# A change to a kernel

A Trainium2 kernel in Tile for eight cores. Each change is traced through the code before it is run; then its result is given, and at the end why.

## The inputs

From the reference program:

~~~python
D_MODEL = 1024
BATCH = 1
SEQ = 1024
DEPTH = 1
MEM_LEN = 256
DIFF_HEADS = 8
DIFF_HEAD_DIM = 64
DIFF_WIDTH = DIFF_HEADS * 2 * DIFF_HEAD_DIM
Q_BLOCK = 128
RET_HEADS = 4
RET_KEY_DIM = 128
RET_VAL_DIM = 256
RET_QK_WIDTH = RET_HEADS * RET_KEY_DIM
RET_WIDTH = RET_HEADS * RET_VAL_DIM
RET_CHUNK = 128
LRU_WIDTH = D_MODEL
LRU_BLOCKS = 8
LRU_BLOCK_W = LRU_WIDTH // LRU_BLOCKS
CONV_WIDTH = 4
LRU_C = 8.0
N_BRANCH = 3
XA_HEADS = 4
XA_HEAD_DIM = 128
XA_WIDTH = XA_HEADS * XA_HEAD_DIM
D_FF = 4 * D_MODEL
IN_WIDTHS = (DIFF_WIDTH, DIFF_WIDTH, DIFF_WIDTH, RET_QK_WIDTH, RET_QK_WIDTH, RET_WIDTH, RET_WIDTH, LRU_WIDTH, LRU_WIDTH, N_BRANCH * D_MODEL)
IN_COLS = 3 * DIFF_WIDTH + 2 * RET_QK_WIDTH + 2 * RET_WIDTH + 2 * LRU_WIDTH + N_BRANCH * D_MODEL
kernel_name = 'hybrid_diffattn_retention_rglru_gated'
~~~

The reference program's inputs, by name, type and shape, before any split over the cores:

~~~text
x: bfloat16 [1, 1024, 1024]
mem: bfloat16 [1, 256, 1024]
norm_mix: bfloat16 [1, 1024]
w_in: bfloat16 [1, 1024, 11264]
diff_lq1: bfloat16 [1, 64]
diff_lk1: bfloat16 [1, 64]
diff_lq2: bfloat16 [1, 64]
diff_lk2: bfloat16 [1, 64]
diff_subln: bfloat16 [1, 128]
lru_conv_w: bfloat16 [1, 4, 1, 1024]
lru_conv_b: bfloat16 [1, 1024]
lru_wa: bfloat16 [1, 8, 128, 128]
lru_ba: bfloat16 [1, 1024]
lru_wx: bfloat16 [1, 8, 128, 128]
lru_bx: bfloat16 [1, 1024]
lru_lambda: bfloat16 [1, 1024]
w_branch: bfloat16 [1, 3, 1024, 1024]
w_out: bfloat16 [1, 1024, 1024]
norm_xattn: bfloat16 [1, 1024]
norm_mem: bfloat16 [1, 1024]
xa_wq: bfloat16 [1, 1024, 512]
xa_wkv: bfloat16 [1, 1024, 1024]
xa_wo: bfloat16 [1, 512, 1024]
norm_mlp: bfloat16 [1, 1024]
mlp_w1: bfloat16 [1, 1024, 4096]
mlp_w2: bfloat16 [1, 4096, 1024]
norm_final: bfloat16 [1024]
~~~

## The kernel

This version passes the check below.

~~~python
from contextlib import ExitStack
import numpy as np
import concourse.bass as bass
import concourse.tile as tile
from concourse import mybir
from concourse.libnrt import PhysicalAddress, get_dma_mask_from_physical, logical_to_physical_core_id
from concourse.kernels.custom_comms.mesh import (
    tile_mesh_allgather_device,
    tile_mesh_alltoall_device,
)
BF = mybir.dt.bfloat16
HF = mybir.dt.float16
F32 = mybir.dt.float32
ACT = mybir.ActivationFunctionType
ALU = mybir.AluOpType
AX = mybir.AxisListType
ALL = ("core_a", "core_b", "hbm")
GROUPS = [list(range(8))]
S = 1024
D = 1024
KT = 8
P = 128
def input_shard_spec():
    return {
        "lru_conv_w": (None, None, None, ALL),
        "lru_conv_b": (None, ALL),
        "lru_wa": (None, ALL, None, None),
        "lru_wx": (None, ALL, None, None),
        "lru_ba": (None, ALL),
        "lru_bx": (None, ALL),
        "lru_lambda": (None, ALL),
        "xa_wkv": (None, None, ALL),
    }
def _tables():
    f = np.float32
    pos = np.arange(S, dtype=f)
    lin = np.linspace(0.0, 1.0, 64, dtype=f)
    angle = np.repeat((f(1.0) / np.power(f(10000.0), lin)).astype(f), 2)
    phase = (angle[:, None] * pos[None, :]).astype(f)
    cos, sin = np.cos(phase), np.sin(phase)
    rot = np.zeros((P, P), f)
    for i in range(64):
        rot[2 * i + 1, 2 * i] = -1.0
        rot[2 * i, 2 * i + 1] = 1.0
    ident = np.eye(P, dtype=f)
    r = np.arange(P)
    neg = np.where(r[None, :] > r[:, None], f(-30000.0), f(0.0)).astype(f)
    ia = np.zeros((P, 2, P), f)
    ma = np.zeros((P, 2, P), f)
    for h in range(2):
        for b in range(2):
            ia[b * 64:(b + 1) * 64, h, :] = ident[h * 64:(h + 1) * 64, :]
            ma[b * 64:(b + 1) * 64, h, :] = neg[h * 64:(h + 1) * 64, :]
    keep = (r[:, None] <= r[None, :]).astype(f)
    big = np.concatenate([cos, sin], axis=1)
    small = np.concatenate([ident, rot, ia.reshape(P, 256), ma.reshape(P, 256), keep], axis=1)
    logg = np.log(1.0 - np.exp2(-5.0 - np.arange(4, dtype=np.float64)))
    hv = np.zeros((8 * P, 8), f)
    for c in range(8):
        lg = logg[c // 2]
        m = np.arange(P)
        hv[c * P:(c + 1) * P, 0] = np.exp(-(m + 1) * lg) * 128.0 ** -0.5
        hv[c * P:(c + 1) * P, 1] = 4.0 * 1e-5 * np.exp(-2.0 * (m + 1) * lg)
        hv[c * P:(c + 1) * P, 2] = np.exp(128.0 * lg)
        hv[c * P:(c + 1) * P, 3] = np.exp((127 - m) * lg) * 128.0 ** -0.5
        hv[c * P:(c + 1) * P, 4:8] = (c % 2) * np.exp(128.0 * np.arange(4) * lg)
    return big.astype(np.float16), small.astype(np.float16), hv
def kernel(tc: tile.TileContext, ins: dict, outs: list) -> None:
    nc = tc.nc
    v, a, pe, gp, sp = nc.vector, nc.scalar, nc.tensor, nc.gpsimd, nc.sync
    out = outs[0]
    big_np, small_np, hv_np = _tables()
    big_t = nc.inline_tensor(big_np, name="tab_big")
    small_t = nc.inline_tensor(small_np, name="tab_small")
    hv_t = nc.inline_tensor(hv_np, name="tab_hv")
    pid = nc.partition_id()
    par = pid % 2
    x_in, w_in = ins["x"], ins["w_in"]
    with (
        tc.sbuf_pool(name="const", bufs=1) as cp,
        tc.sbuf_pool(name="keep", bufs=1) as kp,
        tc.sbuf_pool(name="wts", bufs=1) as wp,
        tc.psum_pool(name="ps", bufs=1) as pp,
    ):
        p1 = ExitStack()
        ap = p1.enter_context(tc.sbuf_pool(name="p1", bufs=1))
        tp = ap
        ep = p1.enter_context(tc.sbuf_pool(name="early", bufs=1))
        def bank(dt=F32, shape=(P, 512)):
            return pp.tile(list(shape), dt, tag="m", bufs=4, name="m")
        wblk = {}
        base = dict(dq=0, dk=1024, dv=2048, rq=3072, rk=3584, rv0=4096, rv1=4096 + P, rg0=5120, rg1=5120 + P, lx=6144, ly=7168, g0=8192, g1=9216, g2=10240)
        def load_block(n):
            wblk[n] = ep.tile([P, KT, P], BF, tag="wblk", bufs=7, name="wblk")
            if n in ("rq", "rk"):
                off = (pid // 2) * P + base[n]
            elif n[:2] in ("rv", "rg"):
                off = (pid // 2) * (2 * P) + base[n]
            else:
                off = pid * P + base[n]
            src = w_in[0, :, bass.ds(off, P)].rearrange("(k p) c -> p k c", p=P)
            sp.dma_start(out=wblk[n][:], in_=src)
        small = cp.tile([P, 896], HF, name="small")
        ident = small[:, 0:128]
        rotm = small[:, 128:256]
        ia = small[:, 256:512].rearrange("p (h c) -> p h c", h=2)
        ma = small[:, 512:768].rearrange("p (h c) -> p h c", h=2)
        keep = small[:, 768:896]
        big = cp.tile([P, 2, 512], HF, name="big")
        hv = cp.tile([P, 8], F32, name="hv")
        ex = cp.tile([P, 1], F32, name="ex")
        v.memset(ex[:], -0.5)
        def rsq(o, i):
            gp.tensor_tensor(o, i, ex[:].to_broadcast(list(i.shape)), ALU.pow)
        vmix = cp.tile([8, P], BF, name="vmix")
        NR = 33
        vec = cp.tile([NR, P], BF, name="vec")
        xts = []
        def load_x(t):
            xr = tp.tile([P, D], BF, tag="w2k", bufs=8, name="xt")
            sp.dma_start(out=xr[:], in_=x_in[0, t * P:(t + 1) * P, :])
            xts.append(xr)
        load_x(0)
        load_x(1)
        sp.dma_start(out=small[:, 0:128], in_=small_t[:, 0:128])
        sp.dma_start(out=vmix[:], in_=ins["norm_mix"][0, :].rearrange("(k p) -> k p", p=P))
        load_x(2)
        load_x(3)
        load_block("lx")
        load_x(4)
        load_x(5)
        load_block("dq")
        load_x(6)
        load_x(7)
        for i, n in enumerate(["norm_xattn", "norm_mem", "norm_mlp"]):
            sp.dma_start(out=vec[8 * i:8 * i + 8, :], in_=ins[n][0, :].rearrange("(k p) -> k p", p=P))
        sp.dma_start(out=vec[24:28, :], in_=ins["lru_conv_w"][0, :, 0, :])
        for i, n in enumerate(["lru_conv_b", "lru_ba", "lru_bx", "lru_lambda", "diff_subln"]):
            sp.dma_start(out=vec[28 + i:29 + i, :], in_=ins[n][0:1, :])
        load_block("dk")
        wax = ap.tile([P, 2, P], BF, name="wax")
        sp.dma_start(out=wax[:, 0], in_=ins["lru_wa"][0, 0, :, :])
        sp.dma_start(out=wax[:, 1], in_=ins["lru_wx"][0, 0, :, :])
        load_block("dv")
        sp.dma_start(out=small[:, 128:896], in_=small_t[:, 128:896])
        lam4 = cp.tile([P, 4, 64], BF, name="lam4")
        for i, n in enumerate(["diff_lq1", "diff_lk1", "diff_lq2", "diff_lk2"]):
            sp.dma_start(out=lam4[:, i, :], in_=ins[n][0, :].partition_broadcast(P))
        for n in ("rv0", "rv1", "ly", "rk", "rq", "rg0"):
            load_block(n)
        sp.dma_start(out=big[:], in_=big_t[:, :].rearrange("p (h s) -> p h s", h=2)[:, :, bass.ds(par * 512, 512)])
        sp.dma_start(out=hv[:], in_=hv_t[bass.ds(pid * P, P), :])
        load_block("rg1")
        memts = []
        for t in range(2):
            m = tp.tile([P, D], BF, tag="w2k", bufs=8, name=f"memt{t}")
            sp.dma_start(out=m[:], in_=ins["mem"][0, t * P:(t + 1) * P, :])
            memts.append(m)
        wkv = ep.tile([P, KT, P], BF, tag="wblk", bufs=7, name="wkv")
        sp.dma_start(out=wkv[:], in_=ins["xa_wkv"][0, :, :].rearrange("(k p) c -> p k c", p=P))
        for n in ("g2", "g1", "g0"):
            load_block(n)
        x_own = kp.tile([P, D], BF, name="x_own")
        sp.dma_start(out=x_own[:], in_=x_in[0, bass.ds(pid * P, P), :])
        late = []
        def chunk():
            if late:
                return late[0].pop(0) if late[0] else wp.tile([P, KT, 512], BF, tag="chunk", bufs=10, name="chunk")
            return wp.tile([P, KT, 512], BF, tag="chunk", bufs=10, name="chunk")
        def load_cols(w2d, c0):
            t = chunk()
            src = w2d[:, c0:c0 + 512].rearrange("(k p) c -> p k c", p=P)
            for k in range(KT):
                sp.dma_start(out=t[:, k], in_=src[:, k])
            return t
        def load_rows(w2d, r0):
            t = chunk()
            tv = t[:].rearrange("p k c -> p (k c)").rearrange("p (k c) -> p k c", k=4)
            src = w2d[r0:r0 + 512, :].rearrange("(k p) c -> p k c", p=P)
            for h in range(2):
                sp.dma_start(out=tv[:, 2 * h:2 * h + 2], in_=src[:, 2 * h:2 * h + 2])
            return tv
        br_w = {}
        for b in (2, 1, 0):
            for hf in range(2):
                br_w[b, hf] = load_cols(ins["w_branch"][0, b], 512 * hf)
        out_w = [load_cols(ins["w_out"][0], 512 * hf) for hf in range(2)]
        identb = cp.tile([P, P], BF, name="identb")
        v.tensor_copy(identb[:], ident)
        gmix = cp.tile([P, KT], F32, name="gmix")
        vp = bank(BF, (P, 48))
        pe.transpose(out=vp[:, 0:8], in_=vmix[:], identity=identb[0:8, 0:8])
        v.tensor_copy(gmix[:], vp[:, 0:8])
        def norm_diag(tiles, tag):
            n = len(tiles)
            ss = tp.tile([P, n], F32, tag="ss", bufs=3, name="ss")
            for j, src in enumerate(tiles):
                junk = tp.tile([P, D], HF, tag="xn", bufs=2, name="xn")
                if j % 2 == 0:
                    a.activation(junk[:], src[:], ACT.Square, accum_out=ss[:, j:j + 1])
                else:
                    v.scalar_tensor_tensor(junk[:], src[:], 1.0, src[:], ALU.mult, ALU.mult, accum_out=ss[:, j:j + 1])
            rs = tp.tile([P, n], F32, tag="rs", bufs=3, name="rs")
            gp.tensor_scalar(rs[:], ss[:], 1.0 / D, 1e-6, ALU.mult, ALU.add)
            rsq(rs[:], rs[:])
            return diag(rs) if tag == "x" else rs
        def diag(rs):
            n = rs.shape[1]
            dgs = tp.tile([P, n, P], HF, tag="w1k", bufs=4, name="dgs")
            for j in range(n):
                v.tensor_scalar(dgs[:, j], ident, rs[:, j:j + 1], None, ALU.mult)
            return dgs
        hT = ep.tile([P, KT, S], HF, name="hT")
        def x_half(hf, dgs):
            sl = slice(hf * 512, (hf + 1) * 512)
            for k in range(KT):
                ps = bank(F32, (P, 4, P))
                for j in range(4):
                    pe.matmul(ps[:, j], lhsT=xts[4 * hf + j][:, k * P:(k + 1) * P], rhs=dgs[:, j], start=True, stop=True)
                if k % 2 == 0:
                    a.activation(hT[:, k, sl], ps[:], ACT.Copy, scale=gmix[:, k:k + 1])
                else:
                    v.tensor_scalar(hT[:, k, sl], ps[:], gmix[:, k:k + 1], None, ALU.mult)
        def proj_fm(n, hf):
            ps = bank()
            for k in range(KT):
                pe.matmul(ps[:], lhsT=wblk[n][:, k], rhs=hT[:, k, hf * 512:(hf + 1) * 512], start=(k == 0), stop=(k == KT - 1))
            return ps
        def proj_rm(n, g4):
            ps = bank(F32, (P, 4, P))
            for j in range(4):
                t = g4 * 4 + j
                for k in range(KT):
                    pe.matmul(ps[:, j], lhsT=hT[:, k, t * P:(t + 1) * P], rhs=wblk[n][:, k], start=(k == 0), stop=(k == KT - 1))
            return ps
        acopy = lambda o, i: a.copy(o, i)
        vcopy = lambda o, i: v.tensor_copy(o, i)
        H = [slice(0, 512), slice(512, 1024)]
        oT0 = ap.tile([P, 8, P], HF, name="oT0")
        split8 = lambda t: t.rearrange("p (r c) -> p r c", r=8)
        rT = {b: kp.tile([P, 8, P], HF, name=f"rT{b}") for b in range(3)}
        flat = lambda t: t.rearrange("p a b -> p (a b)")
        vT = cp.tile([P, NR], F32, name="vT")
        g_mem = vT[:, 8:16]
        sc = cp.tile([P, 12], F32, name="sc")
        dcw = cp.tile([P, 4, P], HF, name="dcw")
        lp = cp.tile([P, 2, 64], F32, name="lp")
        lm = cp.tile([P, 8], F32, name="lm")
        nlam = lm[:, 5:6]
        sub8 = cp.tile([P, 1], F32, name="sub8")
        def small_vectors():
            vp = bank(BF, (P, 48))
            pe.transpose(out=vp[:, 0:NR], in_=vec[:, :], identity=identb[0:NR, 0:NR])
            v.tensor_copy(vT[:], vp[:, 0:NR])
            lamv = vT[:, 31:32]
            v.tensor_scalar(sc[:, 0:1], lamv, -1.0, None, ALU.mult)
            v.tensor_tensor(sc[:, 1:2], lamv, sc[:, 0:1], ALU.min)
            a.activation(sc[:, 2:3], sc[:, 1:2], ACT.Exp)
            a.activation(sc[:, 3:4], sc[:, 2:3], ACT.Ln, bias=1.0)
            v.tensor_scalar(sc[:, 4:5], sc[:, 0:1], 0.0, None, ALU.max)
            v.tensor_tensor(sc[:, 5:6], sc[:, 4:5], sc[:, 3:4], ALU.add)
            v.tensor_scalar(sc[:, 6:7], sc[:, 5:6], 4.0, None, ALU.mult)
            v.tensor_scalar(sc[:, 7:8], sc[:, 5:6], -4.0, None, ALU.mult)
            v.tensor_scalar(sc[:, 8:10], vT[:, 29:31], 0.5, None, ALU.mult)
            for j in range(4):
                v.tensor_scalar(dcw[:, j], ident, vT[:, 24 + j:25 + j], None, ALU.mult)
            v.tensor_scalar(sub8[:], vT[:, 32:33], 0.8 * 128.0 ** 0.5, None, ALU.mult)
            v.tensor_tensor(lp[:], lam4[:, 0::2, :], lam4[:, 1::2, :], ALU.mult)
            v.tensor_reduce(lm[:, 0:2], lp[:], AX.X, ALU.add)
            a.activation(lm[:, 2:4], lm[:, 0:2], ACT.Exp)
            v.tensor_tensor(lm[:, 4:5], lm[:, 3:4], lm[:, 2:3], ALU.subtract)
            v.tensor_scalar(lm[:, 5:6], lm[:, 4:5], -0.2, None, ALU.add)
        lxp = ap.tile([P, S + 4], HF, tag="lxp", name="lxp")
        v.memset(lxp[:, 0:4], 0.0)
        xc = ap.tile([P, S], HF, tag="xc", name="xc")
        tr = ap.tile([P, S], F32, name="tr")
        ti = ap.tile([P, S], HF, tag="ti", name="ti")
        aa = ap.tile([P, S], F32, name="aa")
        m2 = ap.tile([P, S], F32, tag="a5", name="m2")
        ixc = ap.tile([P, S], HF, tag="a4", name="ixc")
        hh = ap.tile([P, S], HF, name="hh")
        m3 = ap.tile([P, S], HF, tag="rgt", name="m3")
        def lru_in(hf):
            v.tensor_copy(lxp[:, 4 + hf * 512:4 + (hf + 1) * 512], proj_fm("lx", hf)[:])
        def lru_conv(hf):
            ps = bank()
            for j in range(4):
                pe.matmul(ps[:], lhsT=dcw[:, j], rhs=lxp[:, 1 + j + hf * 512:1 + j + (hf + 1) * 512], start=(j == 0), stop=(j == 3))
            a.activation(xc[:, H[hf]], ps[:], ACT.Identity, bias=vT[:, 28:29])
        def lru_gates():
            for gi in range(2):
                for hf in range(2):
                    ps = bank()
                    pe.matmul(ps[:], lhsT=wax[:, gi], rhs=xc[:, H[hf]], start=True, stop=True)
                    a.activation((tr, ti)[gi][:, H[hf]], ps[:], ACT.Tanh, bias=sc[:, 8 + gi:9 + gi], scale=0.5)
            a.activation(aa[:], tr[:], ACT.Exp, bias=sc[:, 7:8], scale=sc[:, 7:8])
            a.activation(tr[:], tr[:], ACT.Tanh, bias=sc[:, 6:7], scale=sc[:, 6:7])
            v.scalar_tensor_tensor(ixc[:], ti[:], 1.0, xc[:], ALU.add, ALU.mult)
            v.tensor_tensor(m2[:], aa[:], aa[:], ALU.mult)
            v.scalar_tensor_tensor(m2[:], m2[:], 1.0, tr[:], ALU.add, ALU.mult)
            a.activation(m3[:], m2[:], ACT.Sqrt, scale=0.25)
            v.tensor_tensor(ixc[:], m3[:], ixc[:], ALU.mult)
            v.tensor_tensor_scan(hh[:], aa[:], ixc[:], 0.0, ALU.mult, ALU.add)
        def lru_y():
            pss = [proj_fm("ly", hf) for hf in range(2)]
            gy = ap.tile([P, S], HF, tag="lxp", name="gy")
            for hf in range(2):
                a.activation(gy[:, H[hf]], pss[hf][:], ACT.Gelu_apprx_tanh)
            v.tensor_tensor(gy[:], hh[:], gy[:], ALU.mult)
            tile_mesh_alltoall_device(tc, rT[2][:], split8(gy[:]), replica_groups=GROUPS)
        dq = ap.tile([P, S], HF, name="dq")
        dk = ap.tile([P, S], HF, name="dk")
        dv = ap.tile([P, 8, P], HF, name="dv")
        s0 = ap.tile([P, 8], F32, name="s0")
        att = {}
        def att_q(hf):
            a.activation(dq[:, H[hf]], proj_fm("dq", hf)[:], ACT.Copy, scale=0.125)
        def att_k(hf):
            v.tensor_copy(dk[:, H[hf]], proj_fm("dk", hf)[:])
        def att_v(g4):
            a.copy(dv[:, g4 * 4:g4 * 4 + 4], proj_rm("dv", g4)[:])
        def att_s(i):
            n = (i + 1) * P
            if i < 4:
                one = pp.tile([P, 2, 512], F32, tag="s", bufs=2, name="s")
                sps = [one[:, 0], one[:, 1]]
            else:
                sps = [pp.tile([P, 1024], F32, tag="s", bufs=2, name="s")[:] for _ in range(2)]
            for b0 in range(0, n, 512):
                b1 = min(b0 + 512, n)
                for c in range(2):
                    r0 = slice(64 * c, 64 * c + 64)
                    pe.matmul(sps[c][:, b0:b1], lhsT=dq[r0, i * P:(i + 1) * P], rhs=dk[r0, b0:b1], start=True, stop=b1 < n)
            for h in range(2):
                for c in range(2):
                    r0 = slice(64 * c, 64 * c + 64)
                    pe.matmul(sps[c][:, n - P:n], lhsT=ia[r0, h], rhs=ma[r0, h], start=False, stop=(h == 1))
            nm = tp.tile([P, 2], F32, tag="nm", bufs=4, name="nm")
            if i < 4:
                v.tensor_reduce(nm[:], one[:, :, 0:n], AX.X, ALU.max, negate=True)
            pr, sums = [], []
            for c in range(2):
                if i >= 4:
                    v.tensor_reduce(nm[:, c:c + 1], sps[c][:, 0:n], AX.X, ALU.max, negate=True)
                pb = tp.tile([P, 1024], HF, tag="w2k", bufs=8, name="pb")
                sm = s0[:, i:i + 1] if c == 0 else tp.tile([P, 1], F32, tag="sm", bufs=2, name="sm")[:]
                a.activation(pb[:, 0:n], sps[c][:, 0:n], ACT.Exp, bias=nm[:, c:c + 1], accum_out=sm)
                pr.append(pb)
                sums.append(sm)
            att[i] = pr, sums
        def att_d(i):
            pr, sums = att[i]
            rc = tp.tile([P, 2], F32, tag="rc", bufs=2, name="rc")
            v.reciprocal(rc[:, 0:1], sums[1])
            v.tensor_scalar(rc[:, 1:2], sums[0], rc[:, 0:1], nlam, ALU.mult, ALU.mult)
            dg = tp.tile([P, P], HF, tag="dg", bufs=2, name="dg")
            v.tensor_scalar(dg[:], ident, rc[:, 1:2], None, ALU.mult)
            att[i] = pr, dg
        def att_t(i):
            pr, dg = att[i]
            aT = tp.tile([P, 8, P], HF, tag="xn", bufs=2, name="aT")
            for b0 in range(0, i + 1, 4):
                b1 = min(b0 + 4, i + 1)
                ps = bank(F32, (P, 4, P))
                for kb in range(b0, b1):
                    pe.matmul(ps[:, kb - b0], lhsT=pr[0][:, kb * P:(kb + 1) * P], rhs=ident, start=True, stop=False)
                    pe.matmul(ps[:, kb - b0], lhsT=pr[1][:, kb * P:(kb + 1) * P], rhs=dg[:], start=False, stop=True)
                (acopy if b0 else vcopy)(aT[:, b0:b1], ps[:, 0:b1 - b0])
            att[i] = aT
        def att_o(i):
            g4, j4 = divmod(i, 4)
            if j4 == 0:
                att["po"] = pp.tile([P, 4, P], F32, tag="m", bufs=4, name="po")
            po, aT = att["po"], att[i]
            for kb in range(i + 1):
                pe.matmul(po[:, j4], lhsT=aT[:, kb], rhs=dv[:, kb], start=(kb == 0), stop=(kb == i))
            if j4 < 3:
                return
            ob = tp.tile([P, 4, P], F32, tag="f2k", bufs=2, name="ob")
            a.copy(ob[:], po[:])
            att["ob", g4] = ob
        def att_m(g4):
            ob = att["ob", g4]
            sq = tp.tile([P, 4, P], F32, tag="f2k", bufs=2, name="sq")
            st = tp.tile([P, 12], F32, tag="st", bufs=2, name="st")
            v.tensor_tensor(sq[:], ob[:], ob[:], ALU.mult)
            v.tensor_reduce(st[:, 0:4], sq[:], AX.X, ALU.add)
            sl = s0[:, g4 * 4:g4 * 4 + 4]
            v.scalar_tensor_tensor(st[:, 4:8], sl, 128.0 * 1e-5, sl, ALU.mult, ALU.mult)
            v.tensor_tensor(st[:, 8:12], st[:, 0:4], st[:, 4:8], ALU.add)
            rsq(st[:, 8:12], st[:, 8:12])
            att["n", g4] = ob, st
        def att_n(g4):
            ob, st = att["n", g4]
            on = tp.tile([P, 4, P], HF, tag="w1k", bufs=4, name="on")
            for j in range(4):
                v.tensor_scalar(on[:, j], ob[:, j], st[:, 8 + j:9 + j], None, ALU.mult)
            att["on", g4] = on
        def att_f(g4):
            on = att["on", g4]
            pt = bank(HF, (P, 4, P))
            for j in range(4):
                pe.transpose(out=pt[:, j], in_=on[:, j], identity=ident)
            a.activation(oT0[:, g4 * 4:g4 * 4 + 4], pt[:], ACT.Copy, scale=sub8[:])
            if g4 == 1:
                tile_mesh_alltoall_device(tc, rT[0][:], oT0[:], replica_groups=GROUPS)
        rv = ap.tile([P, 4, 2 * P], HF, name="rv")
        bst = ap.tile([P, 4, 6], F32, name="bst")
        ret = {}
        own = lambda k: hT[:, k, bass.ds(par * 512, 512)]
        def proj_own(n):
            ps = bank()
            for k in range(KT):
                pe.matmul(ps[:], lhsT=wblk[n][:, k], rhs=own(k), start=(k == 0), stop=(k == KT - 1))
            return ps
        def ret_qk(i):
            if not ret:
                ret["qk"] = ap.tile([P, 4, 512], HF, tag="tr", name="qk")
            acopy(ret["qk"][:, i], proj_own(("rq", "rk")[i])[:])
        def ret_v(g):
            ps = bank(F32, (P, 2, 2 * P))
            for j in range(2):
                for b in range(2):
                    for k in range(KT):
                        pe.matmul(ps[:, j, b * P:(b + 1) * P], lhsT=hT[:, k, bass.ds(par * 512 + (2 * g + j) * P, P)], rhs=wblk[f"rv{b}"][:, k], start=(k == 0), stop=(k == KT - 1))
            a.copy(rv[:, 2 * g:2 * g + 2], ps[:])
        def ret_rot(i):
            qk = ret["qk"]
            ps = bank()
            pe.matmul(ps[:], lhsT=rotm, rhs=qk[:, i], start=True, stop=True)
            t1 = tp.tile([P, 512], HF, tag="w1k", bufs=4, name="rt1")
            v.tensor_tensor(t1[:], ps[:], big[:, 1], ALU.mult)
            gp.tensor_tensor(qk[:, 2 + i], qk[:, i], big[:, 0], ALU.mult)
            v.tensor_tensor(qk[:, 2 + i], qk[:, 2 + i], t1[:], ALU.add)
        def ret_kt():
            ret["kc"] = kc = ap.tile([P, 4, P], HF, tag="a4", name="kc")
            pt = bank(HF, (P, 4, P))
            for n in range(4):
                pe.transpose(out=pt[:, n], in_=ret["qk"][:, 3, n * P:(n + 1) * P], identity=ident)
            a.activation(kc[:], pt[:], ACT.Copy, scale=hv[:, 3:4])
            ret["u"] = ap.tile([P, 4, 2 * P], F32, tag="a5", name="u")
        def ret_kv(g):
            kc, u = ret["kc"], ret["u"]
            ps = bank(F32, (P, 2, 2 * P))
            for j in range(2):
                pe.matmul(ps[:, j], lhsT=kc[:, 2 * g + j], rhs=rv[:, 2 * g + j], start=True, stop=True)
            if g == 0:
                v.tensor_copy(u[:, 1], ps[:, 0])
                v.scalar_tensor_tensor(u[:, 2], u[:, 1], hv[:, 2:3], ps[:, 1], ALU.mult, ALU.add)
                return
            us = ap.tile([P, 2 * P], BF, name="us")
            v.scalar_tensor_tensor(u[:, 3], u[:, 2], hv[:, 2:3], ps[:, 0], ALU.mult, ALU.add)
            v.scalar_tensor_tensor(us[:], u[:, 3], hv[:, 2:3], ps[:, 1], ALU.mult, ALU.add)
            ret["ur"] = ur = ap.tile([P, 8, 2 * P], BF, tag="aa", name="ur")
            tile_mesh_allgather_device(tc, ur[:], us[:], "R p f -> S p R f", replica_groups=GROUPS)
        def ret_prev():
            u = ret["u"]
            ret["prev"] = prev = ap.tile([P, 4, 2 * P], BF, tag="xc", name="prev")
            first = ret["ur"][:, bass.ds((pid // 2) * 2, 1)].rearrange("p o f -> p (o f)")
            v.tensor_scalar(prev[:, 0], first, hv[:, 4:5], None, ALU.mult)
            for n in range(1, 4):
                v.scalar_tensor_tensor(prev[:, n], first, hv[:, 4 + n:5 + n], u[:, n], ALU.mult, ALU.add)
        def ret_g(b):
            if b == 0:
                ret["rgt"] = ap.tile([P, 2, 512], HF, tag="rgt", name="rgt")
                ret["sg"] = ap.tile([P, 4, 2, P], HF, tag="ti", name="sg")
            rgt, sg = ret["rgt"], ret["sg"]
            ps = proj_own(f"rg{b}")
            a.activation(rgt[:, b], ps[:], ACT.Tanh, scale=0.5)
            v.scalar_tensor_tensor(sg[:, :, b], rgt[:, b].rearrange("p (n c) -> p n c", n=4), 1.0, ps[:].rearrange("p (n c) -> p n c", n=4), ALU.add, ALU.mult)
        def ret_s():
            qk = ret["qk"]
            ps = bank(F32, (P, 4, P))
            sT = tp.tile([P, 4, P], BF, tag="w1k", bufs=4, name="sT")
            for j in range(4):
                c = slice(j * P, (j + 1) * P)
                pe.matmul(ps[:, j], lhsT=qk[:, 3, c], rhs=qk[:, 2, c], start=True, stop=True)
            v.scalar_tensor_tensor(sT[:], ps[:], hv[:, 0:1], keep.unsqueeze(1).to_broadcast([P, 4, P]), ALU.mult, ALU.mult)
            ret["sT"] = sT
        def ret_o(g):
            qk, sT, prev = ret["qk"], ret["sT"], ret["prev"]
            if g == 0:
                ret["o_r"] = ap.tile([P, 4, 2 * P], F32, tag="a5", name="o_r")
            o_r = ret["o_r"]
            po = bank(F32, (P, 2, 2 * P))
            for j in range(2):
                n = 2 * g + j
                pe.matmul(po[:, j], lhsT=sT[:, n], rhs=rv[:, n], start=True, stop=False)
                pe.matmul(po[:, j], lhsT=qk[:, 2, n * P:(n + 1) * P], rhs=prev[:, n], start=False, stop=True)
            a.copy(o_r[:, 2 * g:2 * g + 2], po[:])
        def ret_bst(g):
            for n in (2 * g, 2 * g + 1):
                v.bn_stats(bst[:, n], ret["o_r"][:, n])
        def ret_n(step):
            o_r = ret["o_r"]
            if step == 0:
                ret["mv"] = mv = ap.tile([P, 4, 2], F32, name="mv")
                for n in range(4):
                    v.bn_aggr(mv[:, n], bst[:, n])
                ret["rr"] = rr = ap.tile([P, 4], F32, name="rr")
                v.tensor_scalar(rr[:], mv[:, :, 1], 4.0, hv[:, 1:2], ALU.mult, ALU.add)
                rsq(rr[:], rr[:])
                ret["sgo"] = sgo = ap.tile([P, 8, 2, P], HF, tag="aa", name="sgo")
                gp.memset(sgo[:, bass.ds(4 - par * 4, 4)], 0.0)
                return
            mv, rr = ret["mv"], ret["rr"]
            ret["o_n"] = o_n = ap.tile([P, 4, 2, P], HF, tag="rgt", name="o_n")
            for n in range(4):
                v.tensor_scalar(o_n[:, n].rearrange("p b c -> p (b c)"), o_r[:, n], mv[:, n, 0:1], rr[:, n:n + 1], ALU.subtract, ALU.mult)
        def ret_f():
            pt = bank(HF, (P, 4, 2, P))
            for n in range(4):
                for b in range(2):
                    pe.transpose(out=pt[:, n, b], in_=ret["o_n"][:, n, b], identity=ident)
            sg, sgo = ret["sg"], ret["sgo"]
            v.tensor_tensor(sgo[:, bass.ds(par * 4, 4)], pt[:], sg[:], ALU.mult)
            ret["rT"] = ap.tile([P, 4, 2, 2 * P], HF, tag="rTw", name="rTw")
            tile_mesh_alltoall_device(tc, ret["rT"][:].rearrange("p a b f -> p (a b) f"), sgo[:].rearrange("p r b c -> p r (b c)"), replica_groups=GROUPS)
        def ret_rT():
            v.tensor_copy(rT[1][:].rearrange("p (a b) c -> p a (b c)", a=4).unsqueeze(2), ret["rT"][:, :, bass.ds(pid // 4, 1)])
        mgs = kp.tile([P, KT, P], HF, name="mgs")
        tg = {b: kp.tile([P, 8, P], HF, name=f"tg{b}") for b in range(3)}
        gsd = {}
        def gate(b, hf):
            if hf == 0:
                gsd[b] = tp.tile([P, S], HF, tag="w2k", bufs=8, name="gs")
            gs = gsd[b][:, H[hf]]
            a.activation(gs, proj_fm(f"g{b}", hf)[:], ACT.Tanh, scale=0.5)
            v.tensor_scalar(gs, gs, 0.5, 0.5, ALU.mult, ALU.add)
            if hf == 1:
                tile_mesh_alltoall_device(tc, tg[b][:], gsd[b][:].rearrange("p (r c) -> p r c", r=8), replica_groups=GROUPS)
        def branch(b, h):
            w = 2 if (b, h) == (0, 1) else 4
            for m0 in range(0, 4, w):
                ps = bank(F32, (P, w, P))
                for m in range(w):
                    for k in range(KT):
                        pe.matmul(ps[:, m], lhsT=br_w[b, h][:, k, (m0 + m) * P:(m0 + m + 1) * P], rhs=rT[b][:, k], start=(k == 0), stop=(k == KT - 1))
                sl = slice(4 * h + m0, 4 * h + m0 + w)
                if b == 2:
                    v.tensor_tensor(mgs[:, sl], tg[b][:, sl], ps[:], ALU.mult)
                else:
                    t = kp.tile([P, w, P], HF, tag="mgt", bufs=2, name="mgt")
                    v.tensor_tensor(t[:], tg[b][:, sl], ps[:], ALU.mult)
                    v.tensor_tensor(mgs[:, sl], mgs[:, sl], t[:], ALU.add)
        kva = kp.tile([P, 8, 256], HF, name="kva")
        mm = {}
        def mem_norm():
            mm["r"] = norm_diag(memts, "m")
            mm["h"] = [tp.tile([P, 4, 2 * P], HF, tag="w2k", bufs=8, name="hmT") for _ in range(2)]
        def mem_diag():
            mm["d"] = diag(mm["r"])
        def mem_t(q):
            for k2 in (2 * q,):
                ps = bank(F32, (P, 2, 2, P))
                for kk in range(2):
                    for t in range(2):
                        pe.matmul(ps[:, kk, t], lhsT=memts[t][:, (k2 + kk) * P:(k2 + kk + 1) * P], rhs=mm["d"][:, t], start=True, stop=True)
                for kk in range(2):
                    dst, g = mm["h"][(k2 + kk) // 4][:, (k2 + kk) % 4], g_mem[:, k2 + kk:k2 + kk + 1]
                    if kk and q < 2:
                        v.tensor_scalar(dst, ps[:, kk].rearrange("p a b -> p (a b)"), g, None, ALU.mult)
                    else:
                        a.activation(dst, ps[:, kk], ACT.Copy, scale=g)
        def mem_kv():
            hmTs = mm["h"]
            kvp = ap.tile([P, 256], HF, name="kvp")
            ps = bank()
            for k in range(KT):
                pe.matmul(ps[:, 0:256], lhsT=wkv[:, k], rhs=hmTs[k // 4][:, k % 4], start=(k == 0), stop=(k == KT - 1))
            for t in range(2):
                for k in range(KT):
                    pe.matmul(ps[:, 256 + t * P:256 + (t + 1) * P], lhsT=hmTs[k // 4][:, k % 4, t * P:(t + 1) * P], rhs=wkv[:, k], start=(k == 0), stop=(k == KT - 1))
            v.tensor_copy(kvp[:], ps[:, bass.ds((pid // 4) * 256, 256)])
            tile_mesh_allgather_device(tc, kva[:], kvp[:], "R p f -> S p R f", replica_groups=GROUPS)
        with tc.manual_schedule(engines={mybir.EngineType.PE, mybir.EngineType.Pool}):
            d0 = norm_diag(xts[0:4], "x")
            x_half(0, d0)
            d1 = norm_diag(xts[4:8], "x")
            lru_in(0)
            att_q(0)
            att_k(0)
            x_half(1, d1)
            lru_in(1)
            small_vectors()
            att_q(1)
            lru_conv(0)
            lru_conv(1)
            att_k(1)
            lru_gates()
            att_s(0)
            att_v(0)
            att_s(1)
            att_d(0)
            att_v(1)
            ret_v(0)
            att_t(0)
            att_d(1)
            ret_v(1)
            att_o(0)
            lru_y()
            att_t(1)
            att_s(2)
            ret_qk(1)
            att_o(1)
            ret_qk(0)
            mem_norm()
            att_d(2)
            att_t(2)
        with tc.manual_schedule(engines={mybir.EngineType.PE, mybir.EngineType.Pool, mybir.EngineType.DVE, mybir.EngineType.Activation}):
            att_s(3)
            ret_rot(1)
            mem_diag()
            att_d(3)
            ret_g(0)
            att_o(2)
            mem_t(0)
            ret_g(1)
            mem_t(1)
            att_t(3)
            att_s(4)
            att_d(4)
            gate(2, 0)
            gate(2, 1)
            att_o(3)
            ret_kt()
            att_t(4)
            att_s(5)
            ret_kv(0)
            att_d(5)
            ret_kv(1)
            gate(1, 0)
            ret_rot(0)
            att_o(4)
            att_t(5)
            att_s(6)
            att_m(0)
            mem_t(2)
            mem_t(3)
            ret_s()
            att_d(6)
            mem_kv()
            att_o(5)
            ret_prev()
            gate(1, 1)
            ret_o(0)
            ret_o(1)
            att_t(6)
            att_s(7)
            ret_bst(0)
            ret_bst(1)
            ret_n(0)
            att_n(0)
            att_d(7)
            gate(0, 0)
            att_o(6)
            att_f(0)
            gate(0, 1)
            att_t(7)
            ret_n(1)
            att_o(7)
            ret_f()
            att_m(1)
            branch(2, 0)
            att_n(1)
            ret_rT()
            branch(2, 1)
            att_f(1)
            branch(1, 0)
            branch(1, 1)
            branch(0, 0)
            branch(0, 1)
        p1.close()
        p2 = ExitStack()
        ap = tp = p2.enter_context(tc.sbuf_pool(name="p2", bufs=1, reuse_waits="tile"))
        lp2 = p2.enter_context(tc.sbuf_pool(name="late", bufs=1, reuse_waits="tile"))
        late.append([lp2.tile([P, KT, 512], BF, name=f"late{i}") for i in range(5)])
        wq_w = load_cols(ins["xa_wq"][0], 0)
        wo_w = load_rows(ins["xa_wo"][0], 0)
        w1_w = [load_cols(ins["mlp_w1"][0], 512 * j) for j in range(8)]
        w2_w = {}
        for hf in range(2):
            for q in range(4):
                w2_w[hf, q] = load_cols(ins["mlp_w2"][0, q * 1024:(q + 1) * 1024, :], 512 * hf)
        gfin = ap.tile([P, D], BF, name="gfin")
        sp.dma_start(out=gfin[:], in_=ins["norm_final"][:].partition_broadcast(P))
        ones = ap.tile([P, 1], BF, name="ones")
        v.memset(ones[:], 1.0)
        def fm(acc, w, rhs, ks, ms, start, stop):
            for m in ms:
                for k in ks:
                    pe.matmul(acc[:, m], lhsT=w(k, m), rhs=rhs[:, k], start=start and k == ks[0] and m == ms[0], stop=stop and k == ks[-1] and m == ms[-1])
        LO, HI = range(4), range(4, 8)
        col = lambda t: (lambda k, m: t[:, k, (m % 4) * P:(m % 4 + 1) * P])
        def gain_evac(dst, src, half, g):
            m = half * 4
            v.tensor_tensor(dst[:, m:m + 2], src[:, 0:2], g[:, m:m + 2].unsqueeze(2).to_broadcast([P, 2, P]), ALU.mult)
            for i in (2, 3):
                a.activation(dst[:, m + i], src[:, i], ACT.Copy, scale=g[:, m + i:m + i + 1])
        def sumsq(xT, nm, c=1.0):
            sq = ap.tile([P, KT, P], BF, tag="sqb", bufs=1, name="sqb")
            for h in range(2):
                a.activation(sq[:, 4 * h:4 * h + 4], xT[h][:], ACT.Square)
            ps = bank()
            ms = ap.tile([P, 1], F32, name=nm)
            def fin():
                for k in range(KT):
                    pe.matmul(ps[:, 0:1], lhsT=sq[:, k], rhs=ones[:], start=(k == 0), stop=(k == KT - 1))
                v.tensor_scalar(ms[:], ps[:, 0:1], c / D, 1e-6 * c, ALU.mult, ALU.add)
                return ms
            return fin
        with tc.manual_schedule(engines={mybir.EngineType.PE, mybir.EngineType.Pool}):
            xT = [pp.tile([P, 4, P], F32, tag="s", bufs=2, name="xT") for _ in range(2)]
            for m in range(KT):
                pe.matmul(xT[m // 4][:, m % 4], lhsT=x_own[:, m * P:(m + 1) * P], rhs=identb[:], start=(m % 4 == 0), stop=False)
            for h in range(2):
                fm(xT[h], col(out_w[h]), mgs, LO, LO, False, False)
            hx = ap.tile([P, KT, P], HF, name="hx")
            for h in range(2):
                fm(xT[h], col(out_w[h]), mgs, HI, LO, False, True)
                gain_evac(hx, xT[h], h, vT[:, 0:8])
            ss1 = sumsq(xT, "ss1", 128.0)
            qp = [bank(F32, (P, 2, P)) for _ in range(2)]
            for g in range(2):
                fm(qp[g], lambda k, m: wq_w[:, k, (2 * g + m) * P:(2 * g + m + 1) * P], hx, LO, range(2), True, False)
            qx = ap.tile([P, 4, P], HF, name="qx")
            for g in range(2):
                fm(qp[g], lambda k, m: wq_w[:, k, (2 * g + m) * P:(2 * g + m + 1) * P], hx, HI, range(2), False, True)
                if g == 0:
                    r1 = ap.tile([P, 1], F32, name="r1")
                    rsq(r1[:], ss1()[:])
                (acopy, vcopy)[g](qx[:, 2 * g:2 * g + 2], qp[g][:])
            x1T = ap.tile([P, KT, P], HF, name="x1T")
            for h in range(2):
                v.tensor_copy(x1T[:, 4 * h:4 * h + 4], xT[h][:])
            sx = [bank(F32, (P, 2, 256)) for _ in range(2)]
            for h in range(4):
                pe.matmul(sx[h // 2][:, h % 2], lhsT=qx[:, h], rhs=kva[:, h, 0:256], start=True, stop=True)
            nmx = ap.tile([P, 4], F32, name="nmx")
            bx = ap.tile([P, 4], F32, name="bx")
            px = ap.tile([P, 4, 256], HF, name="px")
            smx = ap.tile([P, 4], F32, name="smx")
            rsx = ap.tile([P, 4], F32, name="rsx")
            dgx = ap.tile([P, 4, P], HF, name="dgx")
            pxT = ap.tile([P, 8, P], HF, name="pxT")
            ox = ap.tile([P, 4, P], HF, name="ox")
            for h in range(4):
                sh = sx[h // 2][:, h % 2]
                if h % 2 == 0:
                    v.tensor_reduce(nmx[:, h:h + 2], sx[h // 2][:], AX.X, ALU.max, negate=True)
                    v.tensor_scalar(bx[:, h:h + 2], nmx[:, h:h + 2], r1[:], None, ALU.mult)
                a.activation(px[:, h], sh, ACT.Exp, bias=bx[:, h:h + 1], scale=r1[:], accum_out=smx[:, h:h + 1])
                v.reciprocal(rsx[:, h:h + 1], smx[:, h:h + 1])
                v.tensor_scalar(dgx[:, h], ident, rsx[:, h:h + 1], None, ALU.mult)
            xT = [pp.tile([P, 4, P], F32, tag="s", bufs=2, name="xT") for _ in range(2)]
            for m in range(KT):
                pe.matmul(xT[m // 4][:, m % 4], lhsT=ident, rhs=x1T[:, m], start=(m % 4 == 0), stop=False)
            for g in range(2):
                pt = bank(F32, (P, 4, P))
                for h in (2 * g, 2 * g + 1):
                    for t in range(2):
                        pe.matmul(pt[:, (h % 2) * 2 + t], lhsT=px[:, h, t * P:(t + 1) * P], rhs=dgx[:, h], start=True, stop=True)
                a.copy(pxT[:, 4 * g:4 * g + 2], pt[:, 0:2])
                v.tensor_copy(pxT[:, 4 * g + 2:4 * g + 4], pt[:, 2:4])
            for g in range(2):
                po = bank(F32, (P, 2, P))
                for h in range(2):
                    for t in range(2):
                        pe.matmul(po[:, h], lhsT=kva[:, 4 + 2 * g + h, t * P:(t + 1) * P], rhs=pxT[:, (2 * g + h) * 2 + t], start=(t == 0), stop=(t == 1))
                (acopy, vcopy)[g](ox[:, 2 * g:2 * g + 2], po[:])
            hf_ = ap.tile([P, KT, P], HF, name="hf_")
            wo_col = lambda h: (lambda k, m: wo_w[:, k, (4 * h + m) * P:(4 * h + m + 1) * P])
            for h in range(2):
                fm(xT[h], wo_col(h), ox, range(2), LO, False, False)
            for h in range(2):
                fm(xT[h], wo_col(h), ox, range(2, 4), LO, False, True)
                gain_evac(hf_, xT[h], h, vT[:, 16:24])
            x2T = ap.tile([P, KT, P], HF, name="x2T")
            for h in range(2):
                v.tensor_copy(x2T[:, 4 * h:4 * h + 4], xT[h][:])
            ss2 = sumsq(xT, "ss2")
            r2 = ap.tile([P, 1], F32, name="r2")
            x2 = ap.tile([P, D], F32, name="x2")
            aTm = ap.tile([P, 32, P], BF, name="aTm")
            for j in range(8):
                ps = bank(F32, (P, 4, P))
                fm(ps, col(w1_w[j]), hf_, LO, LO, True, False)
                fm(ps, col(w1_w[j]), hf_, HI, LO, False, True)
                rl = tp.tile([P, 4, P], BF, tag="rl", bufs=2, name="rl")
                a.activation(rl[:], ps[:], ACT.Relu)
                v.tensor_tensor(aTm[:, 4 * j:4 * j + 4], rl[:], rl[:], ALU.mult)
                if j == 2:
                    v.reciprocal(r2[:], ss2()[:])
                if j == 3:
                    pt = bank(HF, (P, KT, P))
                    for k in range(KT):
                        pe.transpose(out=pt[:, k], in_=x2T[:, k], identity=ident)
                    v.tensor_copy(x2[:], flat(pt[:]))
            x3 = ap.tile([P, D], F32, name="x3")
            pieces = [(0, 512), (512, 768), (768, 1024)]
            ss3 = ap.tile([P, 3], F32, name="ss3")
            for i, (c0, c1) in enumerate(pieces):
                acc = bank(F32, (P, c1 - c0))
                for kk in range(32):
                    pe.matmul(acc[:], lhsT=aTm[:, kk], rhs=w2_w[c0 // 512, kk // 8][:, kk % 8, c0 % 512:c0 % 512 + c1 - c0], start=(kk == 0), stop=(kk == 31))
                v.scalar_tensor_tensor(x3[:, c0:c1], acc[:], r2[:], x2[:, c0:c1], ALU.mult, ALU.add)
                junk = ap.tile([P, 512], BF, tag="junk", bufs=1, name="junk")
                a.activation(junk[:, 0:c1 - c0], x3[:, c0:c1], ACT.Square, accum_out=ss3[:, i:i + 1])
                v.tensor_tensor(x3[:, c0:c1], x3[:, c0:c1], gfin[:, c0:c1], ALU.mult)
        r3 = ap.tile([P, 2], F32, name="r3")
        v.tensor_tensor(r3[:, 0:1], ss3[:, 0:1], ss3[:, 1:2], ALU.add)
        v.tensor_scalar(r3[:, 0:1], r3[:, 0:1], 1.0 / D, 1e-6, ALU.mult, ALU.add)
        gp.tensor_scalar(r3[:, 1:2], ss3[:, 2:3], 1.0 / D, r3[:, 0:1], ALU.mult, ALU.add)
        rsq(r3[:, 1:2], r3[:, 1:2])
        NP = 4
        W = D // NP
        y = [ap.tile([P, W], BF, name=f"y{i}") for i in range(NP)]
        for i in range(NP):
            c = slice(i * W, (i + 1) * W)
            if i % 2 == 0:
                v.tensor_scalar(y[i][:], x3[:, c], r3[:, 1:2], None, ALU.mult)
            else:
                a.activation(y[i][:], x3[:, c], ACT.Copy, scale=r3[:, 1:2])
        ya = [ap.tile([P, 8, W], BF, name=f"ya{i}") for i in range(NP)]
        with tc.collective(replica_groups=GROUPS, shared_outs=[t[:] for t in ya], sems=NP) as cc:
            for arm in tc.SwitchCoreId([mybir.EngineType.Pool, mybir.EngineType.SP], n=256):
                rank = arm.logical % 8
                phys = lambda r: logical_to_physical_core_id(arm.logical - rank + r, arm.node_id_4, trn_type="TRN2")
                mask = lambda r: get_dma_mask_from_physical(phys(r), phys(0))
                dst = PhysicalAddress.from_phys(phys(0), node_id=arm.node_id_4)
                for i in range(NP):
                    cc.remote_dma(ya[i][:, rank], y[i][:], remote_sem=cc.sems[i], pid=dst.pnc, routing_id=dst.rid, dma_engine_mask=mask(rank))
                if rank == 0:
                    for i in range(NP):
                        cc.wait_inc(cc.sems[i], sum(mask(r).bit_count() for r in range(8)), acquire=[ya[i][:]])
                        sp.dma_start(out=out[0, :, i * W:(i + 1) * W].rearrange("(r p) d -> p r d", p=P), in_=ya[i][:])
        p2.close()
~~~

## The check

Each version is built for the chip and then run in the instruction-level simulator with its race detector on. The run must end, and the outputs must be finite and agree with the reference within bounds. A version can fail by a data race, a semaphore race, a deadlock, NaN or inf, wrong values, a read of memory that it has not written, or a refusal by the build. The simulator fills memory that was never written with NaN and refuses most reads of bytes that still belong to an earlier tile. Tile gives a tile its slot at its first write; tiles of one tag take their slots in the order in which the code first writes them, while other ready work may be reordered; a deadlock over slots is found when the kernel is built.

## Change 1, to the kernel above

~~~diff
--- before.py
+++ after.py
@@ -381,10 +381,13 @@
             att["ob", g4] = ob
         def att_m(g4):
             ob = att["ob", g4]
-            sq = tp.tile([P, 4, P], F32, tag="f2k", bufs=2, name="sq")
             st = tp.tile([P, 12], F32, tag="st", bufs=2, name="st")
-            v.tensor_tensor(sq[:], ob[:], ob[:], ALU.mult)
-            v.tensor_reduce(st[:, 0:4], sq[:], AX.X, ALU.add)
+            sq = kp.tile([P, 4, P], BF, tag="mgt", bufs=2, name="sq")
+            for j in range(4):
+                if g4 == 0 or j % 2:
+                    a.activation(sq[:, j], ob[:, j], ACT.Square, accum_out=st[:, j:j + 1])
+                else:
+                    v.scalar_tensor_tensor(sq[:, j], ob[:, j], 1.0, ob[:, j], ALU.mult, ALU.mult, accum_out=st[:, j:j + 1])
             sl = s0[:, g4 * 4:g4 * 4 + 4]
             v.scalar_tensor_tensor(st[:, 4:8], sl, 128.0 * 1e-5, sl, ALU.mult, ALU.mult)
             v.tensor_tensor(st[:, 8:12], st[:, 0:4], st[:, 4:8], ALU.add)
@@ -621,6 +624,7 @@
             att_s(4)
             att_d(4)
             gate(2, 0)
+            ret_rot(0)
             gate(2, 1)
             att_o(3)
             ret_kt()
@@ -630,38 +634,37 @@
             att_d(5)
             ret_kv(1)
             gate(1, 0)
-            ret_rot(0)
             att_o(4)
+            mem_t(2)
+            mem_t(3)
             att_t(5)
             att_s(6)
+            ret_prev()
+            att_d(6)
+            ret_s()
             att_m(0)
-            mem_t(2)
-            mem_t(3)
-            ret_s()
-            att_d(6)
+            att_o(5)
+            gate(1, 1)
             mem_kv()
-            att_o(5)
-            ret_prev()
-            gate(1, 1)
+            att_t(6)
             ret_o(0)
             ret_o(1)
-            att_t(6)
             att_s(7)
             ret_bst(0)
             ret_bst(1)
+            att_d(7)
             ret_n(0)
-            att_n(0)
-            att_d(7)
             gate(0, 0)
             att_o(6)
-            att_f(0)
             gate(0, 1)
             att_t(7)
             ret_n(1)
             att_o(7)
             ret_f()
             att_m(1)
+            att_n(0)
             branch(2, 0)
+            att_f(0)
             att_n(1)
             ret_rT()
             branch(2, 1)
~~~

### Trace

1. The hunks in order:
   - `att_m`: the F32 `sq` on tag `f2k` goes. A BF `sq` [P,4,P] on `kp` tag `mgt` (bufs=2) replaces it, and the multiply and reduce become four squares with `accum_out=st[:, j:j + 1]`.
   - `ret_rot(0)` moves up between `gate(2, 0)` and `gate(2, 1)` (tags `w1k`, `m`; `qk[:, 2]`).
   - `mem_t(2)`, `mem_t(3)` go before `att_t(5)` (tag `w2k`).
   - `ret_prev`, `att_d(6)`, `ret_s`, `att_m(0)`, `att_o(5)`, `gate(1, 1)`, `mem_kv`, `att_t(6)` are reordered (tags `xc`, `w1k`, `w2k`; two collectives swap).
   - `att_d(7)` goes before `ret_n(0)`.
   - `att_n(0)` goes after `att_m(1)`, and `att_f(0)` after `branch(2, 0)`.

2. Are the new operands legal and written? `ob` is F32 in SBUF, written by `a.copy(ob[:], po[:])`. For g4=0, ACT squares j=0..3. For g4=1, DVE takes j=0,2 and ACT j=1,3. Each writes its own `st` column, so 0:4 is complete before `st[:, 8:12]` sums it. The sum is in F32 `st`; the BF `sq` is never read, so its rounding reaches nothing. The Trainium skill (ScalarE activation tables) says the accumulator output adds the fp32 results along the free dim, which is the 128-wide sum that the old reduce gave. Values stay equal up to rounding.

3. Can `mgt` deadlock or overflow? `sq` is 4·128·2 = 1024 B, the size of the largest `mgt` tile, so space does not grow. First-write order is sq0, sq1, then the four tiles of `branch(1, ·)` and `branch(0, ·)` onwards (`branch(0, 1)` makes two). Both `sq` tiles have their last access in `att_m`, before `branch(1, 0)`. Both slots are free by then.

4. Does the delayed `att_n(0)` strand `f2k` or `st`? `f2k` now carries ob0 and ob1 only. ob1 is written at `att_o(7)` while ob0 still waits for `att_n(0)`: two tiles in two slots. `st` has st0 and st1 live together, again two of two. With the old `sq` still on `f2k`, the later `att_n(0)` would have made a third tile wait; the removal of that line closes this.

5. Does `w2k` (8 slots, all tiles 2048 B) hold when `mem_t(2)` first writes the second `hmT`? At that point the live tiles are memt0, memt1, hmT0, two pb of i=5 (read by the later `att_t(5)`), gs2 if its exchange is still pending, and gs1: seven. The second hmT makes eight, so it fits even without gs2's release. `mem_t(3)` then ends both memt, and `att_t(5)` ends pb5. `att_s(6)` finds at least four free: hmT0, hmT1, gs2 and gs1 remain. At `att_s(7)`, `mem_kv` has ended both hmT and `att_t(6)` has ended pb6. Gate 0's tile also fits.

6. `w1k`, bufs=4: order is dgs, dgs, rt1(1), memory dgs, rt1(0), sT, on0, on1. rt1(0) comes while the memory dgs lives until `mem_t(3)`; the two x dgs ended in the first block and rt1(1) at its add. sT lives to `ret_o(1)`, and then on0 and on1 come. At most two or three are live.

7. Single-slot tags with `ret_prev` earlier: does `prev` overwrite a live `xc`? Its last readers are `lru_gates`, in the first block. `prev` reads `u[:, 1..3]` and `ur`, both written through `ret_kv(1)`, which still precedes it. `o_r` takes `a5` in `ret_o(0)`, after `ret_prev` reads `u`. `sgo` takes `aa` in `ret_n(0)`, also after. `o_n` takes `rgt` after `ret_g(1)`. No reader is behind its replacer.

8. `ret_rot(0)` reads `qk[:, 0]`, written by `ret_qk(0)` in the first block, and writes `qk[:, 2]`, read first by `ret_s`. `ret_s` still precedes `ret_o(0)`, which reads sT and prev. These dependencies close.

9. Attention order: dg and rc have bufs=2. dg6 is read at `att_t(6)`, and dg7 is written after it. aT on `xn`: `att_o(5)` still precedes `att_t(6)`. `att_f(0)` still precedes `att_f(1)`, which starts the exchange of `oT0`, so its first half is written.

10. PSUM: tag `m` has four banks. `po` for g4=1 holds one from `att_o(4)` to `att_o(7)`; every moved function takes one and evacuates it itself. At `branch(2, 0)` `po` is already copied. On the four ordered engines, each evacuation waits on nothing later in the list. DVE's `ret_prev` may wait for the gather, but that gather was traced at `ret_kv(1)`.

11. `gate(1, 1)`'s exchange now precedes `mem_kv`'s gather. The list has no rank condition, so all cores issue the same order, and the destinations `tg[1]` and `kva` are separate. The collective helpers' bodies are left out; nothing printed ties these two calls together.

12. No fault was found. The riskiest access is the second `hmT` write with eight tiles possibly live on `w2k`; `bufs=8` closes it exactly. Next is ob1 beside ob0 on `f2k`, closed by moving `sq` away. The remaining doubt is the unseen collective bodies. The forecast is a pass.

Verdict before the run: it passes the check (chance of passing: 87 in 100).

### Result

The version passed the check.

## Why change 1 passed

A near version deadlocked:

~~~text
concourse.bass_interp.DeadlockException: Deadlock detected!
Tile sq_1353 (needed by I-1355, InstActivation from kernel.py::388) is waiting for a slot of tag 'f2k' of pool 'p1' (bufs=2); all of that tag's slots are held by ob_1333, ob_979.
Tile chunk_1681 (needed by I-1682, InstDMACopy from kernel.py::174) is waiting for a slot of tag 'chunk' (without tag= or offset=, a tile's tag is its name) of pool 'wts' (bufs=10); all of that tag's slots are held by chunk_1654, chunk_1663, chunk_1672, chunk_209, chunk_218, chunk_227, chunk_236, chunk_245, chunk_254, chunk_263.
If the tiles on a line above must be live at the same time, raise bufs= for their tag or give some of them another tag.
[cut]
~~~

From that version to this one:

~~~diff
--- before.py
+++ after.py
@@ -383,5 +383,5 @@
             ob = att["ob", g4]
             st = tp.tile([P, 12], F32, tag="st", bufs=2, name="st")
-            sq = tp.tile([P, 4, P], F32, tag="f2k", bufs=2, name="sq")
+            sq = kp.tile([P, 4, P], BF, tag="mgt", bufs=2, name="sq")
             for j in range(4):
                 if g4 == 0 or j % 2:
~~~

The easiest place to break was tag `f2k` (`bufs=2`). The change moves `att_n(0)` behind `att_m(1)`, and `att_n(0)` is the last reader of ob0. When `att_o(7)` writes ob1, both slots are therefore held. In this version `sq = kp.tile([P, 4, P], BF, tag="mgt", bufs=2, name="sq")` takes no third `f2k` tile. Its `mgt` slots are still free, since the `mgt` tiles of `branch` first appear in `branch(1, 0)`.

The near version kept `sq` on `f2k`. Its message has `sq_1353` waiting for a slot held by `ob_1333` and `ob_979`, which are ob1 and ob0, since `att_o` makes only these two `ob` tiles. The second block orders DVE by hand, so `att_n(0)` cannot pass the part of `att_m(1)` that needs `sq`, and ob0 is never released. The `chunk_1681` line is likely a follower: the weights holding those slots are released by branch, output and MLP work that stands behind the stall.

The rule, that a tile waits until a tag slot is released, comes from the code's `bufs=2` and the message. In the earlier kernel `att_n(0)` stood before `att_o(7)`, so ob0 was gone before ob1 and `sq` shared the two slots. The near version gives no program.

On a chip. No chip run of this version is shown, and a pass in the simulator leaves that open.

The trace in hindsight. The forecast was right. Step 4 decided it: two `ob` tiles in two slots, and a third tile waiting if `sq` had stayed; the near version's message confirms that. Two steps have false counts. Step 3 says "the four tiles of `branch(1, ·)` and `branch(0, ·)`"; there are five, two for b=1, one for `branch(0, 0)` and two for `branch(0, 1)`. Step 10 says "every moved function takes one"; `att_t(6)` takes two banks (b0 = 0 and 4), while `att_m` and `ret_prev` take none. Neither alters the finding. The w2k count of eight recounts correctly. Step 11 rested on the collective helpers' bodies, which are left out; the pass settles the swapped order for the simulator only.

To carry over. When a tile's last reader is moved later in a hand-ordered block, recount every tile of its tag that is first written before that reader, scratch tiles included, against `bufs`.
